# Reordering the TensorE stream around the routing queries: an earlier projection matmul, query passes split by operand part, and per-head waits before tile 1's key scores

A Trainium2 kernel in raw Bass, reviewed for correctness before it was run.

## The reference

~~~python
import math
import jax, jax.numpy as jnp
from jax import lax
import numpy as np
D_MODEL = 1024
BATCH = 1
SEQ = 512
DEPTH = 1
N_MEM = 256
HEAD_DIM = 64
SSD_HEADS = 6
SSD_WIDTH = SSD_HEADS * HEAD_DIM
SSD_GROUPS = 2
SSD_STATE = 64
SSD_CONV = 4
SSD_CHUNK = 128
SSD_CONV_CH = SSD_WIDTH + 2 * SSD_GROUPS * SSD_STATE
SB_HEADS = 6
SB_WIDTH = SB_HEADS * HEAD_DIM
SB_BLOCK = 128
MEM_HEADS = 4
MEM_WIDTH = MEM_HEADS * HEAD_DIM
D_MIX = SSD_WIDTH + SB_WIDTH + MEM_WIDTH
IN_SPLITS = [SSD_WIDTH, SSD_CONV_CH, SSD_HEADS, SB_WIDTH, SB_WIDTH, SB_WIDTH, MEM_WIDTH]
D_IN = sum(IN_SPLITS)
PEER_HEADS = 8
PEER_NKEYS = 128
PEER_EXPERTS = PEER_NKEYS * PEER_NKEYS
PEER_DKEY = 128
PEER_TOPK = 16
PEER_BLOCK = 128
EPS = 1e-6
kernel_name = "hymba_ssd_stickbreak_peer_trunk"
def rmsnorm(x, g):
    xf = x.astype(jnp.float32)
    y = xf * lax.rsqrt(jnp.mean(xf * xf, axis=-1, keepdims=True) + EPS)
    return (y * g.astype(jnp.float32)).astype(x.dtype)
def causal_depthwise_conv(x, w, b):
    k_w, ch = w.shape
    y = lax.conv_general_dilated(
        x, w.astype(x.dtype)[:, None, :], window_strides=(1,), padding=[(k_w - 1, 0)],
        dimension_numbers=("NWC", "WIO", "NWC"), feature_group_count=ch)
    return y + b.astype(x.dtype)
def ssd_scan(xh, dt, a, bm, cm):
    bsz, seqlen, nh, hp = xh.shape
    ns = bm.shape[-1]
    q = SSD_CHUNK
    nc = seqlen // q
    xdt = (xh * dt[..., None]).reshape(bsz, nc, q, nh, hp)
    adt = (dt * a).reshape(bsz, nc, q, nh)
    bm = bm.reshape(bsz, nc, q, nh, ns)
    cm = cm.reshape(bsz, nc, q, nh, ns)
    a_cs = jnp.cumsum(adt, axis=2)
    seg = a_cs[:, :, :, None, :] - a_cs[:, :, None, :, :]
    causal = jnp.tril(jnp.ones((q, q), dtype=bool))[None, None, :, :, None]
    lmat = jnp.exp(jnp.where(causal, seg, -jnp.inf))
    y_diag = jnp.einsum("bclhn,bcshn,bclsh,bcshp->bclhp", cm, bm, lmat, xdt)
    decay_s = jnp.exp(a_cs[:, :, -1:, :] - a_cs)
    states = jnp.einsum("bclhn,bclh,bclhp->bchpn", bm, decay_s, xdt)
    chunk_decay = jnp.exp(a_cs[:, :, -1, :])
    def step(h, inp):
        s_c, d_c = inp
        return h * d_c[:, :, None, None] + s_c, h
    h0 = jnp.zeros((bsz, nh, hp, ns), dtype=jnp.float32)
    _, h_in = lax.scan(step, h0, (jnp.swapaxes(states, 0, 1), jnp.swapaxes(chunk_decay, 0, 1)))
    h_in = jnp.swapaxes(h_in, 0, 1)
    y_off = jnp.einsum("bclhn,bchpn,bclh->bclhp", cm, h_in, jnp.exp(a_cs))
    return (y_diag + y_off).reshape(bsz, seqlen, nh, hp)
def ssd_mixer(u_z, u_xbc, u_dt, conv_w, conv_b, dt_bias, a_log, d_skip, norm_g):
    bsz, seqlen, _ = u_z.shape
    xbc = jax.nn.silu(causal_depthwise_conv(u_xbc, conv_w, conv_b))
    xs, bs, cs = jnp.split(xbc, [SSD_WIDTH, SSD_WIDTH + SSD_GROUPS * SSD_STATE], axis=-1)
    rep = SSD_HEADS // SSD_GROUPS
    xh = xs.reshape(bsz, seqlen, SSD_HEADS, HEAD_DIM).astype(jnp.float32)
    bm = jnp.repeat(bs.reshape(bsz, seqlen, SSD_GROUPS, SSD_STATE), rep, axis=2).astype(jnp.float32)
    cm = jnp.repeat(cs.reshape(bsz, seqlen, SSD_GROUPS, SSD_STATE), rep, axis=2).astype(jnp.float32)
    dt = jax.nn.softplus(u_dt.astype(jnp.float32) + dt_bias.astype(jnp.float32))
    a = -jnp.exp(a_log.astype(jnp.float32))
    y = ssd_scan(xh, dt, a, bm, cm) + xh * d_skip.astype(jnp.float32)[:, None]
    y = y.reshape(bsz, seqlen, SSD_WIDTH)
    return rmsnorm(y * jax.nn.silu(u_z.astype(jnp.float32)), norm_g)
def stick_breaking_attention(q, k, v):
    bsz, seqlen, nh, dh = q.shape
    q = jnp.transpose(q, (0, 2, 1, 3))
    k = jnp.transpose(k, (0, 2, 1, 3))
    v = jnp.transpose(v, (0, 2, 1, 3))
    scale = dh ** -0.5
    outs = []
    for i in range(seqlen // SB_BLOCK):
        start = i * SB_BLOCK
        end = start + SB_BLOCK
        qb = q[:, :, start:end]
        kp = k[:, :, :end]
        vp = v[:, :, :end]
        z = jnp.einsum("bhqd,bhkd->bhqk", qb, kp).astype(jnp.float32) * scale
        strict = jnp.arange(end)[None, :] < jnp.arange(start, end)[:, None]
        log_beta = jax.nn.log_sigmoid(z)
        log_keep = jnp.where(strict, jax.nn.log_sigmoid(-z), 0.0)
        suffix = lax.cumsum(log_keep, axis=3, reverse=True) - log_keep
        w = jnp.where(strict, jnp.exp(log_beta + suffix), 0.0)
        outs.append(jnp.einsum("bhqk,bhkd->bhqd", w.astype(vp.dtype), vp))
    out = jnp.concatenate(outs, axis=2)
    return jnp.transpose(out, (0, 2, 1, 3)).reshape(bsz, seqlen, nh * dh)
def memory_cross_attention(q, mk, mv, qg, kg):
    bsz, seqlen, nh, dh = q.shape
    q = rmsnorm(q, qg)
    mk = rmsnorm(mk, kg)
    s = jnp.einsum("bshd,bmhd->bhsm", q, mk).astype(jnp.float32) * (dh ** -0.5)
    p = jax.nn.softmax(s, axis=-1)
    o = jnp.einsum("bhsm,bmhd->bshd", p.astype(mv.dtype), mv)
    return o.reshape(bsz, seqlen, nh * dh)
def peer_ffn(h, wq, keys, u_tab, v_tab):
    bsz, seqlen, d = h.shape
    t = bsz * seqlen
    hf = h.reshape(t, d)
    q = (hf @ wq).reshape(t, PEER_HEADS, 2, PEER_DKEY // 2)
    scores = jnp.einsum("thcd,hcnd->thcn", q, keys).astype(jnp.float32)
    s_top, i_top = lax.top_k(scores, PEER_TOPK)
    cand = s_top[:, :, 0, :, None] + s_top[:, :, 1, None, :]
    cand_idx = i_top[:, :, 0, :, None] * PEER_NKEYS + i_top[:, :, 1, None, :]
    best, pos = lax.top_k(cand.reshape(t, PEER_HEADS, PEER_TOPK * PEER_TOPK), PEER_TOPK)
    eidx = jnp.take_along_axis(cand_idx.reshape(t, PEER_HEADS, PEER_TOPK * PEER_TOPK), pos, axis=-1)
    gates = jax.nn.softmax(best, axis=-1)
    def block(args):
        xb, ib, gb = args
        act = jax.nn.gelu(jnp.einsum("thkd,td->thk", u_tab[ib], xb).astype(jnp.float32), approximate=False)
        w = (gb * act).astype(xb.dtype)
        return jnp.einsum("thk,thkd->td", w, v_tab[ib])
    nb = t // PEER_BLOCK
    out = lax.map(block, (hf.reshape(nb, PEER_BLOCK, d),
                          eidx.reshape(nb, PEER_BLOCK, PEER_HEADS, PEER_TOPK),
                          gates.reshape(nb, PEER_BLOCK, PEER_HEADS, PEER_TOPK)))
    return out.reshape(bsz, seqlen, d)
def setup_inputs(seed: int = 0) -> dict:
    key = jax.random.key(seed)
    ks = jax.random.split(key, 24)
    f32 = jnp.float32
    L = DEPTH
    def nrm(k, shape, scale):
        return jax.random.normal(k, shape, dtype=f32) * scale
    def gain(k, shape):
        return 1.0 + 0.05 * jax.random.normal(k, shape, dtype=f32)
    dt0 = jnp.exp(jax.random.uniform(ks[5], (L, SSD_HEADS), dtype=f32,
                                     minval=math.log(1e-3), maxval=math.log(1e-1)))
    dt_bias = dt0 + jnp.log(-jnp.expm1(-dt0))
    a_log = jnp.log(jax.random.uniform(ks[6], (L, SSD_HEADS), dtype=f32, minval=1.0, maxval=16.0))
    return {
        "x": nrm(ks[0], (BATCH, SEQ, D_MODEL), 1.0),
        "mem": nrm(ks[1], (BATCH, N_MEM, D_MODEL), 1.0),
        "norm1_g": gain(ks[2], (L, D_MODEL)),
        "w_in": nrm(ks[3], (L, D_MODEL, D_IN), D_MODEL ** -0.5),
        "conv_w": nrm(ks[4], (L, SSD_CONV, SSD_CONV_CH), SSD_CONV ** -0.5),
        "conv_b": nrm(ks[7], (L, SSD_CONV_CH), 0.02),
        "dt_bias": dt_bias,
        "a_log": a_log,
        "d_skip": gain(ks[8], (L, SSD_HEADS)),
        "ssd_norm_g": gain(ks[9], (L, SSD_WIDTH)),
        "sb_out_g": gain(ks[10], (L, SB_WIDTH)),
        "mem_norm_g": gain(ks[11], (L, D_MODEL)),
        "w_mem_kv": nrm(ks[12], (L, D_MODEL, 2 * MEM_WIDTH), D_MODEL ** -0.5),
        "mq_norm_g": gain(ks[13], (L, HEAD_DIM)),
        "mk_norm_g": gain(ks[14], (L, HEAD_DIM)),
        "mem_out_g": gain(ks[15], (L, MEM_WIDTH)),
        "w_out": nrm(ks[16], (L, D_MIX, D_MODEL), D_MIX ** -0.5),
        "norm2_g": gain(ks[17], (L, D_MODEL)),
        "peer_wq": nrm(ks[18], (L, D_MODEL, PEER_HEADS * PEER_DKEY), D_MODEL ** -0.5),
        "peer_keys": nrm(ks[19], (L, PEER_HEADS, 2, PEER_NKEYS, PEER_DKEY // 2), (PEER_DKEY // 2) ** -0.5),
        "peer_u": nrm(ks[20], (L, PEER_EXPERTS, D_MODEL), D_MODEL ** -0.5),
        "peer_v": nrm(ks[21], (L, PEER_EXPERTS, D_MODEL), PEER_HEADS ** -0.5),
    }
def reference(x, mem, norm1_g, w_in, conv_w, conv_b, dt_bias, a_log, d_skip, ssd_norm_g,
              sb_out_g, mem_norm_g, w_mem_kv, mq_norm_g, mk_norm_g, mem_out_g, w_out,
              norm2_g, peer_wq, peer_keys, peer_u, peer_v):
    bsz, seqlen, _ = x.shape
    split_pts = list(np.cumsum(IN_SPLITS)[:-1])
    for l in range(DEPTH):
        h = rmsnorm(x, norm1_g[l])
        proj = h @ w_in[l]
        u_z, u_xbc, u_dt, q_sb, k_sb, v_sb, q_mem = jnp.split(proj, split_pts, axis=-1)
        y_ssd = ssd_mixer(u_z, u_xbc, u_dt, conv_w[l], conv_b[l], dt_bias[l], a_log[l],
                          d_skip[l], ssd_norm_g[l])
        hs = (bsz, seqlen, SB_HEADS, HEAD_DIM)
        y_sb = stick_breaking_attention(q_sb.reshape(hs), k_sb.reshape(hs), v_sb.reshape(hs))
        y_sb = rmsnorm(y_sb, sb_out_g[l])
        mem_kv = rmsnorm(mem, mem_norm_g[l]) @ w_mem_kv[l]
        mk, mv = jnp.split(mem_kv, 2, axis=-1)
        mhs = (bsz, N_MEM, MEM_HEADS, HEAD_DIM)
        y_mem = memory_cross_attention(q_mem.reshape(bsz, seqlen, MEM_HEADS, HEAD_DIM),
                                       mk.reshape(mhs), mv.reshape(mhs), mq_norm_g[l], mk_norm_g[l])
        y_mem = rmsnorm(y_mem, mem_out_g[l])
        y = jnp.concatenate([y_ssd.astype(x.dtype), y_sb.astype(x.dtype), y_mem.astype(x.dtype)], axis=-1) @ w_out[l]
        x = x + y.astype(x.dtype)
        h2 = rmsnorm(x, norm2_g[l])
        x = x + peer_ffn(h2, peer_wq[l], peer_keys[l], peer_u[l], peer_v[l]).astype(x.dtype)
    return x
_drawn_inputs = setup_inputs
def setup_inputs(seed=0):
    import zlib
    import numpy as np
    out = dict(_drawn_inputs(seed))
    spreads = {}
    factors = {'conv_b': 3.287}
    for name, (base, spread) in spreads.items():
        noise = np.random.default_rng([zlib.crc32(name.encode()), seed]).standard_normal(out[name].shape)
        drawn = base * np.exp(spread * noise) if base else spread * noise
        out[name] = __import__('jax').numpy.asarray(drawn.astype(out[name].dtype))
    for name, factor in factors.items():
        out[name] = (out[name] * factor).astype(out[name].dtype)
    return out
~~~

## The kernel before

This version passed the check below.

Parts that the change does not touch are left out, as marked.

~~~python
from contextlib import ExitStack
import numpy as np
import concourse.bass as bass
from concourse import mybir
F32 = mybir.dt.float32
F32R = mybir.dt.float32r
U32 = mybir.dt.uint32
ALU = mybir.AluOpType
ACT = mybir.ActivationFunctionType
AX = mybir.AxisListType
P = 128
D = 1024
DC = D // P
T = 512
NT = T // P
M = 256
MT = M // P
HD = 64
SSD_H, SSD_G, CONV = 6, 2, 4
HPG = SSD_H // SSD_G
SSD_W = SSD_H * HD
CONV_CH = SSD_W + 2 * SSD_G * HD
SC, CC = SSD_W // P, CONV_CH // P
SB_H, SB_W = 6, 384
MEM_H, MEM_W = 4, 256
EPS = 1e-6
PH = 8
NK = 128
TOPK = 16
HK = PH * TOPK
NE = NK * NK
TG = P
TD = T - TG
DT = TD // P
NEG = -3.0e38
CHUNKS = ([("xbc", SSD_W + P * i) for i in range(CC)]
# ... lines 37 to 41 left out
CHUNK_OF, LAST_USE = {}, []
# ... lines 43 to 46 left out
DT_COL, V_COL = SSD_W + CONV_CH, SSD_W + CONV_CH + SSD_H + 2 * SB_W
VD = SB_W + SSD_H
SPLIT = [n for n, (kind, _) in enumerate(CHUNKS) if n >= 2 and kind in ("xbc", "q", "k", "z", "qm")]
RING = 8
T0_BANKS, TURN_BANKS = (5, 6), (7, 0)
PASSES = NK // 4
UR = 8
ROUTE_AT = [0, 0, 36, 72]
ROUTE_U, ROUTE_DOTS = 18, 8
HOT_AT = [20, 56, 92]
REST_AT = 108
EARLY_DOTS = 4
SPLIT_HEADS = 2
WQ_EARLY = 3
WIDE, NARROW = [4, 5, 5, 4, 5], [3, 4, 4, 3, 4]
TICK_WORK = 4 * WIDE + [6] + NARROW + [0] + NARROW + [0, 3, 2, 9, 9, 10, 2, 10, 9, 9]
TICKS = len(TICK_WORK)
PAIR_AT = [sum(TOPK // (b + 1) for b in range(a)) for a in range(TOPK)]
PAIRS = PAIR_AT[-1] + 1
SOFT_TICK = 33
AHEAD = 2
FIRST_DOWN = 113
CHUNK_T = 32
CPT = P // CHUNK_T
CHUNKS_G = TD // CHUNK_T
# ... lines 72 to 75 left out
SOFT_AT = [lowered_at(t, SOFT_TICK) + 1 for t in range(NT)]
LAST_U = [0, 4, 8, 14, 20, PASSES]
SB_N = 1280
SB_AT = (0, 512, 1024, 896)
SB_PART = {"A": slice(0, 512), "B": slice(512, 1024), "C": slice(1024, 1280)}
SB_KEYS = {"A": (0,), "B": (1, 3), "C": (2,)}
STEPS = [("ssd", 0, 0), ("mem", 0, 0), ("sv", 2, 0), ("st", 0, 0), ("mem", 0, 1), ("ssd", 0, 1), ("mem", 0, 2),
# ... lines 83 to 87 left out
def step_jobs(kind, c, t):
    if kind == "ssd":
        return [f"{a}{t}" for a in ("tr", "cb", "dec", "segA", "segB", "ea") if not (a == "ea" and t == 0)]
    if kind == "st":
        return [f"st{t}"] if t < NT - 1 else []
# ... lines 93 to 99 left out
PROJ = [("Z", 0), "q1", "k1", "q2", ("K", 0), "k2", ("K", 1), "z0", ("V", 0), ("Z", 1), "z1", "z2", "qm0", ("K", 2), "qm1",
        ("K", 3), "ssqm", "mk0", ("V", 1), ("Z", 2), "mk1", "rowm", "mv0", "mv1", ("K", 4), "mkss0", "mkss1", "qmss", ("K", 5)]
JOBS = (["xbc0", "xbc1", "xbc2", "ssqx", "xbc3", "rowx", "xbc4"] + [f"v{t}" for t in range(NT)] + ["q0", "k0"]
# ... lines 103 to 105 left out
JOB = {name: n for n, name in enumerate(JOBS)}
def trunk(nc, xT_d, x_d, memT_d, wch_d, wv_d, par_d, dtb_d, alog_d, g2row_d, wout_d, wq_d, keys_d,
          uT_d, u_d, v_d, out_d):
    gates_d = nc.dram_tensor("gates_scratch", [P, CHUNKS_G, NK, CHUNK_T], F32).ap()
    acts_d = nc.dram_tensor("acts_scratch", [NK, P, TD], F32).ap()
    x1_d = nc.dram_tensor("x1_scratch", [P, NT, D], F32).ap()
    ctx = ExitStack()
    with ctx:
        def sem(name):
            return ctx.enter_context(nc.semaphore(name))
        def sb(name, shape, dt=F32, where=ctx):
            return where.enter_context(nc.sbuf_tensor(name, shape, dt))
        psum = ctx.enter_context(nc.psum_tensor("psum", [P, 8, 512], F32))
        def at(kib, name, shape, dt=F32):
            with ExitStack() as place:
                if kib:
                    place.enter_context(nc.sbuf_tensor(f"below_{name}", [P, int(kib * 256)], F32))
                return place.enter_context(nc.sbuf_tensor(name, shape, dt))
# ... lines 124 to 168 left out
        pq0, h2T0 = at(9, "pq0", [P, PH, P]), at(180, "h2T0", [P, DC, P])
        hhi, hlo = at(127, "hhi", [P, DC, TD], F32R), at(139, "hlo", [P, DC, TD], F32R)
        urow = [at(151 + 4 * k if k < 6 else 195 + 4 * (k - 6), f"urow{k}", [P, D])[:] for k in range(UR)]
        pqT, act_s = at(45, "pqT", [P, PH, TD]), at(57, "act_s", [P, 4, TD])
# ... lines 173 to 226 left out
        def _(sp):
# ... lines 228 to 278 left out
            for i in range(NK - 4):
# ... lines 280 to 286 left out
                k, now = divmod(i - FIRST_DOWN, 3)
                if now == 0 and 0 <= k < 4:
                    if k == 0:
                        sp.wait_ge(s["g_full"], 16 * DT + 2)
# ... lines 291 to 300 left out
            def turn(q, last):
                for r in range(8):
                    if last and r >= 4:
                        return
                    k = r % 4
# ... lines 306 to 309 left out
                    load_a(k, 8 * q + (r + 4))
                    if k == 3 and not last:
                        load_g(r // 4, 2 * q + (r // 4 + 2))
            for n, (a, b) in enumerate(zip(LAST_U, LAST_U[1:])):
# ... lines 314 to 317 left out
                with sp.Fori(a // 2, min(b, PASSES - 2) // 2) as q:
                    turn(q, False)
            turn(PASSES // 2 - 1, True)
            sp.dma_start(x1b, x1_d).then_inc(s["x_in"], 16)
# ... lines 322 to 388 left out
        def _(pe):
# ... lines 390 to 416 left out
            def channels(name, n, rhs, width):
                if n in SPLIT:
# ... lines 419 to 421 left out
                    for c in range(DC):
                        mm(o, bhi[i % 4][:, c, :], xhi[:, c, :], c == 0, False)
                        mm(o, bhi[i % 4][:, c, :], xlo[:, c, :], False, False)
                    pe.wait_ge(s["blo_ready"], i + 1)
                    for c in range(DC):
                        last = mm(o, wringlo[:, n % RING, c, :], xhi[:, c, :], False, c == DC - 1)
                    done(last, name)
                    return
# ... lines 430 to 444 left out
            def x_tokens(t):
                o = job(f"v{t}")[:, 0:VD]
                pe.wait_ge(s["vwlo_ready"], 1)
                for l_, r_ in ((xhi, vwhi), (xlo, vwhi), (xhi, vwlo)):
                    for c in range(DC):
                        last = mm(o, l_[:, c, t * P:(t + 1) * P], r_[:, c, :], l_ is xhi and r_ is vwhi and c == 0,
                                  r_ is vwlo and c == DC - 1)
                done(last, f"v{t}")
            def x_channels(kind, i):
# ... lines 454 to 465 left out
            def logits(c):
# ... lines 467 to 469 left out
                for p in SB_PART:
                    both = [job(f"sz{2 * c + e}{p}") for e in range(2)]
                    a = 0
                    for j in SB_KEYS[p]:
                        n = T - j * P
                        for e in range(2):
                            r_ = slice(HD * e, HD * (e + 1))
                            mm(both[e][:, a:a + n], kT[r_, c, j * P:(j + 1) * P], qT[r_, c, j * P:T], True, False)
                        for e in range(2):
                            last = mm(both[e][:, a:a + P], identr[:], maskr[:], False, True)
                            if j == SB_KEYS[p][-1]:
                                done(last, f"sz{2 * c + e}{p}")
                        a += n
            def kept(h):
                pe.wait_ge(s["nklo_ready"], h + 1)
                def twice(o, a, n, which, b, first, last):
                    mm(o[:, a:a + n], which[:], nkhi[:, b:b + n], first, False)
                    return mm(o[:, a:a + n], which[:], nklo[:, b:b + n], False, last)
                o = job(f"sk{h}A")
                twice(o, 0, 512, from_onr, 0, True, False)
                twice(o, 128, 384, onesr, 512, False, False)
                twice(o, 256, 256, onesr, 1024, False, False)
                done(twice(o, 384, 128, onesr, 896, False, True), f"sk{h}A")
                o = job(f"sk{h}B")
                twice(o, 0, 512, from_onr, 512, True, False)
                twice(o, 128, 256, onesr, 1024, False, False)
                done(twice(o, 256, 128, onesr, 896, False, True), f"sk{h}B")
                o = job(f"sk{h}C")
                twice(o, 0, 256, from_onr, 1024, True, False)
                done(twice(o, 128, 128, onesr, 896, False, True), f"sk{h}C")
            def values(c):
                o = job(f"sv{c}")
# ... lines 502 to 605 left out
                    pe.wait_ge(s["pn_ready"], n + 1)
                    for e in range(2):
                        for m in range(MT):
                            last = nc.tensor.transpose(o[:, (2 * e + m) * P:(2 * e + m + 1) * P],
                                                       pr[n % 3][:, e, m * P:(m + 1) * P], ident[:])
                    done(last, f"pT{c}{u}")
            def mem_values(c):
                o = job(f"ym{c}")
                freed(pe, f"pT{c}{NT - 1}")
                for m in range(MT):
                    for e in range(2):
                        last = mm(o[HD * e:HD * (e + 1), :], mvrow[:, m, HD * (2 * c + e):HD * (2 * c + e + 1)],
                                  pT[:, e, m, :], m == 0, m == MT - 1)
                done(last, f"ym{c}")
            pe.wait_ge(s["silu_done"], CC)
            pe.wait_ge(s["mem_scaled"], DC + 2)
            freed(pe, f"mv{MT - 1}")
            def sum_heads():
                o = job("sbss")
                for i in range(SC):
                    pe.wait_ge(s["sqs_ready"], i + 1)
                    last = mm(o, ones[:], sqs[:, i, :], i == 0, i == SC - 1)
                done(last, "sbss")
            def mixed(i):
                if i == 0:
                    pe.wait_ge(s["m_ready"], NT)
                    pe.wait_ge(s["cdec_ready"], NT - 1)
                    freed(pe, f"st{NT - 2}")
                o = job(f"y{i}")
                pair = [(2 * i + e, HD * e) for e in range(2)]
                for t in range(NT):
                    for h, a in pair:
                        last = mm(o[a:a + HD, t * P:(t + 1) * P], xn[:, t, HD * h:HD * (h + 1)], lm[:, t, h, :], True, t == 0)
                    for h, a in pair if t else ():
                        r_ = slice(HD * (h // HPG), HD * (h // HPG + 1))
                        last = mm(o[a:a + HD, t * P:(t + 1) * P], state[r_, t, h % HPG, :], cdec[r_, t, h % HPG, :], False, True)
                done(last, f"y{i}")
            for kind, c, t in STEPS:
                if kind == "ssd":
                    ssd(t)
                elif kind == "st":
                    new_state(t)
                elif kind == "mem":
                    memory(c, t)
                elif kind == "ym":
                    mem_values(c)
                elif kind == "sv":
                    values(c)
                elif kind == "sn":
                    sum_heads()
                elif kind == "y":
                    mixed(c)
            o = job("ssqym")
            for i in range(2):
                pe.wait_ge(s["sqym_ready"], i + 1)
                last = mm(o, ones[:], sq[:, i, :], i == 0, i == 1)
            done(last, "ssqym")
            o = job("ssqy")
            for i in range(SC):
                pe.wait_ge(s["sqy_ready"], i + 1)
                last = mm(o, ones[:], cin[:, i, 0:T], i == 0, i == SC - 1)
            done(last, "ssqy")
            def all_freed(b):
                pe.wait_ge(job_free[b], len([n for n in range(len(JOBS)) if n % 8 == b]))
            def t0_bank(e):
                if e >= 2:
                    pe.wait_ge(s["t0_free"], e - 1)
                return psum[:, T0_BANKS[e % 2], :]
            order = (3, 4, 5, 6, 7, 0, 1, 2)
            def project(n, channels_):
                t, half = divmod(n, 2)
                o = t0_bank(n) if n < 2 else psum[:, 1 + (n - 2) % 4, :]
                if n >= 6:
                    pe.wait_ge(s["x1_ready"], n - 3)
                for c in channels_:
                    if n < 2 and c == 6:
                        pe.wait_ge(s["ymem_ready"], 2)
                    if n < 2 and c == 0:
                        pe.wait_ge(s["ymix_ready"], SC)
                    last = mm(o, ymix[:, c, t * P:(t + 1) * P], wout[:, c, half * 512:(half + 1) * 512],
                              c == order[0], c == order[-1])
                if channels_[-1] == order[-1]:
                    last.then_inc(s["o_full"], 1)
            def turn0(half):
                pe.wait_ge(s["h2row_ready"], 1)
                o = t0_bank(2 + half)
                for i in range(4):
                    c = 4 * half + i
                    last = nc.tensor.transpose(o[:, i * P:(i + 1) * P], h2row[:, 0, c * P:(c + 1) * P], ident[:])
                last.then_inc(s["h2t0_full"], 1)
            def queries0(part):
                o = t0_bank(4 + part)
                if part == 0:
                    pe.wait_ge(s["t0_free"], 4)
                    pe.wait_ge(s["wq_in"], 16)
                for h in range(4 * part, 4 * part + 4):
                    for c in range(DC):
                        last = mm(o[:, (h % 4) * P:(h % 4 + 1) * P], wq[:, c, h * P:(h + 1) * P],
                                  h2T0[:, c, :], c == 0, c == DC - 1)
                last.then_inc(s["pq0_full"], 1)
            def key_scores0(half):
                both = [t0_bank(6 + 2 * half + c) for c in range(2)]
                if half == 0:
                    pe.wait_ge(s["tables_in"], 32)
                for h in range(4 * half, 4 * half + 4):
                    for c in range(2):
                        r_ = slice(HD * c, HD * (c + 1))
                        last = mm(both[c][:, (h % 4) * P:(h % 4 + 1) * P], pq0[r_, h, :], keysT[r_, h, :])
                        if h % 4 == 3:
                            last.then_inc(s["sco_full"], 1)
            def turn(t):
                pe.wait_ge(s["h2row_ready"], t + 1)
                for half in range(2):
                    m = 2 * (t - 1) + half
                    if m >= 2:
                        pe.wait_ge(s["hlo_ready"], m - 1)
                    for i in range(4):
                        c = 4 * half + i
                        last = nc.tensor.transpose(psum[:, TURN_BANKS[half], i * P:(i + 1) * P],
                                                   h2row[:, 1, c * P:(c + 1) * P], ident[:])
                    last.then_inc(s["h2t_full"], 1)
            pe.wait_ge(s["wout_in"], 16)
            pe.wait_ge(s["sbmix_ready"], SC)
            all_freed(T0_BANKS[0])
            project(0, order[:3])
            all_freed(T0_BANKS[1])
            project(1, order[:3])
            project(0, order[3:])
            project(1, order[3:])
            for b in range(8):
                if b not in T0_BANKS:
                    all_freed(b)
            project(2, order)
            turn0(0)
            turn0(1)
            queries0(0)
            queries0(1)
            project(3, order[:1])
            key_scores0(0)
            project(3, order[1:3])
            key_scores0(1)
            project(3, order[3:])
            project(4, order)
            project(5, order)
            turn(1)
            project(6, order)
            turn(2)
            project(7, order)
            def queries_high(h, columns):
                out, hi = psum[:, 4 + h % 4, columns], wq_parts(h)[0]
                pe.wait_ge(s["wqhi_ready"], h + 1)
                for c in range(DC):
                    mm(out, hi[:, c, :], hhi[:, c, columns], c == 0, False)
                    mm(out, hi[:, c, :], hlo[:, c, columns], False, False)
            def queries_low(h, columns):
                out, lo = psum[:, 4 + h % 4, columns], wq_parts(h)[1]
                pe.wait_ge(s["wqlo_ready"], h + 1)
                for c in range(DC):
                    last = mm(out, lo[:, c, :], hhi[:, c, columns], False, c == DC - 1)
                return last
            first_two, third = slice(0, 2 * P), slice(2 * P, TD)
            pe.wait_ge(s["hlo_ready"], 4)
            pe.wait_ge(s["x1_ready"], 6)
            pe.wait_ge(s["t0_free"], 10)
            queries_high(0, first_two)
            queries_low(0, first_two)
            queries_high(1, first_two)
            turn(3)
            queries_low(1, first_two)
            pe.wait_ge(s["x1_ready"], 2 * NT)
            def key_scores(t):
                pe.wait_ge(s["sco_ready"], 4 * t)
                if t > 1:
                    pe.wait_ge(s["g_free"], 16 * (t - 2) + 2)
                for h in range(PH):
                    for c in range(2):
                        r_ = slice(HD * c, HD * (c + 1))
                        last = mm(psum[:, 4 + 2 * c + h // 4, (h % 4) * P:(h % 4 + 1) * P],
                                  pqT[r_, h, (t - 1) * P:t * P], keysT[r_, h, :])
                        if h % 4 == 3:
                            last.then_inc(s["sco_full"], 1)
            def up(k, i):
                pe.wait_ge(s["uhi_ready"], i + 1)
                pe.wait_ge(s["act_ready"], i + 1)
                out = psum[:, k % 2, 0:TD]
                for c in range(DC):
                    mm(out, uhi[:, k, c, :], hhi[:, c, :], c == 0, False)
                    mm(out, uhi[:, k, c, :], hlo[:, c, :], False, False)
                pe.wait_ge(s["u_split"], i + 1)
                for c in range(DC):
                    last = mm(out, ulo[:, k, c, :], hhi[:, c, :], False, c == DC - 1)
                last.then_inc(s["p1_done"], 1)
            def turned(tt):
                pe.wait_ge(s["routed_ready"], tt + 2)
                if tt:
                    pe.wait_ge(s["rT_ready"], tt)
                for i in range(3):
                    last = nc.tensor.transpose(psum[:, 2, i * P:(i + 1) * P], routed[:, i, :], ident[:])
                last.then_inc(s["rT_full"], 1)
            def gates(tt, q, n):
                k, a = n % 2, HOT_AT[tt] // 4
                step = 4 * q + (16 * tt - 4 * a + n + 1)
                pe.wait_ge(s["hot_compared"], 8 * q + 2 * (16 * tt - 4 * a + n + 1))
                pe.wait_ge(s["hotB_ready"], step)
                pe.wait_ge(s["g_free"], step)
                for i in range(8):
                    last = mm(psum[:, 4 + 2 * k + i // 4, (i % 4) * P:(i % 4 + 1) * P], hotB[:, k, i, :], hotA[:, k, i, :])
                last.then_inc(s["g_full"], 1)
            def ups(a, b):
                if a // 4 < b // 4:
                    with pe.Fori(a // 4, b // 4) as q:
                        for k in range(4):
                            up(k, 4 * q + k)
                for i in range(b // 4 * 4, b):
                    up(i % 4, i)
            pe.sem_inc(s["g_full"], 2)
            pe.sem_inc(s["p1_done"], 4)
            pe.wait_ge(s["hlo_ready"], 6)
            for h in range(PH):
                if h >= 4:
                    pe.wait_ge(s["pq_ready"], h - 3)
                columns = third if h < SPLIT_HEADS else slice(0, TD)
                queries_high(h, columns)
                queries_low(h, columns).then_inc(s["pq_full"], 1)
            pe.wait_ge(s["pq_ready"], PH)
            key_scores(1)
            for t in range(1, NT):
                a, h = ROUTE_AT[t], HOT_AT[t - 1]
                if t < NT - 1:
                    ups(a, h - 4)
                    key_scores(t + 1)
                    ups(h - 4, h - 2)
                else:
                    ups(a, h - 2)
                turned(t - 1)
                up((h - 2) % 4, h - 2)
                up((h - 1) % 4, h - 1)
                pe.wait_ge(s["sco_ready"], 4 * min(t + 2, NT))
                with pe.Fori(h // 4, h // 4 + 4) as q:
                    for k in range(4):
                        gates(t - 1, q, k)
                        up(k, 4 * q + k)
            ups(REST_AT, NK - 4)
            pe.wait_ge(s["g_free"], 16 * DT + 2)
            pe.wait_ge(s["zero_ready"], 1)
            for b in range(2, 8):
                mm(psum[:, b, :], zr[:, 0:P], zr[:])
            pe.sem_inc(s["p2_done"], 4)
            def down(k, i):
                pe.wait_ge(s["v_split"], i + 1)
                pe.wait_ge(s["w_ready"], i + 5)
                for t in range(DT):
                    for l_, r_ in ((whi, vhi), (whi, vlo), (wlo, vhi)):
                        for half in range(2):
                            last = nc.tensor.matmul(psum[:, 2 + 2 * t + half, :], l_[:, k, t * P:(t + 1) * P],
                                                    r_[:, k, half * 512:(half + 1) * 512], start=False, stop=True,
                                                    skip_group_check=True)
                    last.then_inc(s["p2_done" if t == DT - 1 else "tile_done"], 1)
            for n, (a, b) in enumerate(zip(LAST_U, LAST_U[1:])):
                if n < 4:
                    up(n, NK - 4 + n)
                with pe.Fori(a, b) as q:
                    for k in range(4):
                        down(k, 4 * q + k)
        @block.scalar
        def _(act):
            a_ = nc.scalar.activation
            link = chain(act, s["achain"])
            def exp_ln_tables():
                act.preload_act_table_set("natural_log_exp_and_others")
            def upper_chunks(*which):
                for i in which:
                    n = SPLIT[i]
                    act.wait_ge(w_in[n % RING], 16 * (n // RING + 1))
                    if i >= 4:
                        full(act, LAST_USE[SPLIT[i - 4]])
                    a_(bhi[i % 4], wring[:, n % RING], ACT.Copy).then_inc(s["bhi_ready"], 1)
            exp_ln_tables()
            for c in range(DC):
                act.wait_ge(s["xg_ready"], c + 1)
                a_(xhi[:, c, :], xg[:, c, :], ACT.Copy).then_inc(s["xhi_ready"], 1)
            for c in range(DC):
                act.wait_ge(s["head_in" if c < 2 else f"xT_in{c // 2 * 2}"], 32 if c < 2 else 16)
                if c >= 2:
                    act.wait_ge(s["sq_used"], c - 1)
                a_(sq[:, c % 2, :], xT[:, c, :], ACT.Square).then_inc(s["sq_ready"], 1)
            upper_chunks(0, 1)
            act.wait_ge(s["wv_in"], 16)
            act.wait_ge(s["sq_ready"], DC)
            a_(vwhi[:], wv[:], ACT.Copy).then_inc(s["vwhi_ready"], 1)
            upper_chunks(2, 3)
            act.wait_ge(s["consts"], 1)
            full(act, "ssqx")
            link(a_(rsB[:], bank("ssqx"), ACT.Ln, scale=1.0 / D, bias=eps[:, 0:1]))
            free(a_(rsB[:], rsB[:], ACT.Exp, scale=-0.5), "ssqx")
            full(act, "rowx")
            free(a_(rowr[:, 0:NT], bank("rowx")[:, 0:NT], ACT.Copy), "rowx")
            def x_tokens(t):
                full(act, f"v{t}")
                if t == 0:
                    freed(act, "rowx")
                o = bank(f"v{t}")
                a_(vrow[:, t, :], o[:, 0:SB_W], ACT.Copy, scale=rowr[:, t:t + 1]).then_inc(s["vrow_ready"], 1)
                act.wait_ge(s["vrow_ready"], t + 1)
                free(a_(dts[:, 0, t, :], o[:, SB_W:VD], ACT.Copy, scale=rowr[:, t:t + 1]), f"v{t}")
            upper_chunks(4, 5, 6)
            for t in range(NT):
                x_tokens(t)
            act.wait_ge(s["wdt_in"], 32)
            a_(alog[:], alog[:], ACT.Exp).then_inc(s["dtp"], 1)
            act.wait_ge(s["dt_ready"], 1)
            link(a_(dts[:, 2], dts[:, 1], ACT.Exp, scale=-1.0))
            a_(dts[:, 2], dts[:, 2], ACT.Ln, bias=1.0).then_inc(s["dtp"], 1)
            for i in range(CC):
                act.wait_ge(s["conv_ready"], i + 1)
                a_(xcT[:, i, :], xcT[:, i, :], ACT.Silu).then_inc(s["silu_done"], 1)
            exp_ln_tables()
            for out, in_, scale in ((from_onr, from_on, 1.0), (onesr, ones, 1.0), (identr, ident, 1.0),
                                    (maskr, from_on, -2.0 ** 30)):
                a_(out[:], in_[:], ACT.Copy, scale=scale).then_inc(s["sb_consts"], 1)
            def front(c):
                if c:
                    full(act, f"sv{c - 1}")
                    act.wait_ge(s["nklo_ready"], 2 * c)
                for p, cols in SB_PART.items():
                    for e in range(2):
                        name = f"sz{2 * c + e}{p}"
                        full(act, name)
                        o = bank(name)[:, 0:cols.stop - cols.start]
                        a_(zs[:, e, cols], o, ACT.Copy, scale=HD ** -0.5).then_inc(s["zs_ready"], 1)
                        free(a_(nk[:, e, cols], o, ACT.Abs, scale=HD ** -0.5), name)
                for e in range(2):
                    for p in SB_PART:
                        freed(act, f"sz{2 * c + e}{p}")
                    link(a_(nk[:, e, :], nk[:, e, :], ACT.Exp, scale=-1.0))
                    a_(nk[:, e, :], nk[:, e, :], ACT.Ln, bias=1.0).then_inc(s["lk_ready"], 1)
            def upper_nk(h):
                act.wait_ge(s["nk_ready"], h + 1)
                if h:
                    full(act, f"sk{h - 1}C")
                a_(nkhi[:], nk[:, h % 2, :], ACT.Copy).then_inc(s["nkhi_ready"], 1)
            def weights(h):
                for p in SB_PART:
                    freed(act, f"sk{h}{p}")
                a_(zs[:, h % 2, :], zs[:, h % 2, :], ACT.Exp).then_inc(s["sb_w"], 1)
            upper_chunks(7, 8)
            front(0)
            upper_nk(0)
            upper_chunks(9, 10)
            upper_nk(1)
            weights(0)
            upper_chunks(11, 12)
            weights(1)
            act.wait_ge(s["memT_in"], 16)
            full(act, "ssqx")
            for c in range(DC):
                a_(sqm[c], memT[:, c, :], ACT.Square).then_inc(s["memsq_ready"], 1)
            upper_chunks(13)
            front(1)
            upper_nk(2)
# ... lines 966 to 1052 left out
            for kind, c, t in STEPS:
# ... lines 1054 to 1064 left out
                elif kind == "zs":
                    gates_silu()
                elif kind == "y" and c == 0:
                    square_head_pair(2)
                elif kind == "y":
# ... lines 1070 to 1088 left out
            def turned0(half):
                act.wait_ge(s["h2t0_full"], half + 1)
                a_(h2T0[:, 4 * half:4 * half + 4, :], t0_bank(2 + half).rearrange("p (c l) -> p c l", c=4),
                   ACT.Copy).then_inc(s["t0_free"], 1)
            def queries0(part):
                act.wait_ge(s["pq0_full"], part + 1)
                a_(pq0[:, 4 * part:4 * part + 4, :], t0_bank(4 + part).rearrange("p (h l) -> p h l", h=4),
                   ACT.Copy).then_inc(s["t0_free"], 1)
            def key_scores0(i):
# ... lines 1098 to 1103 left out
            def upper_h2(m):
                t, half = 1 + m // 2, m % 2
                act.wait_ge(s["h2t_full"], m + 1)
                a_(hhi[:, 4 * half:4 * half + 4, (t - 1) * P:t * P], psum[:, TURN_BANKS[half], :].rearrange("p (c l) -> p c l", c=4),
                   ACT.Copy).then_inc(s["hhi_ready"], 1)
            def upper_wq(h):
                if h >= WQ_EARLY + 2:
# ... lines 1111 to 1116 left out
            for h in range(WQ_EARLY):
                upper_wq(h)
            for part in range(2):
                queries0(part)
            for i in range(4):
                key_scores0(i)
# ... lines 1123 to 1167 left out
            def stage_gates(n):
                k, c = n % 2, n // 4
                act.wait_ge(s["g_full"], n + 3)
                if n % 4 == 0 and c >= 2:
                    act.wait_ge(gate_stored[c % 2], 16 * (c // 2))
                by_key = psum[:, 4 + 2 * k:6 + 2 * k, :].rearrange("p b (t i) -> p i (b t)", t=4)
                a_(stage[c % 2][:, :, 8 * (n % 4):8 * (n % 4) + 8], by_key, ACT.Copy).then_inc(s["g_free"], 1)
            for h in range(PH):
                act.wait_ge(s["pq_full"], h + 1)
                a_(pqT[:, h, :], psum[:, 4 + h % 4, 0:TD], ACT.Copy).then_inc(s["pq_ready"], 1)
                if WQ_EARLY + 2 <= h + 2 < PH:
                    upper_wq(h + 2)
# ... lines 1180 to 1225 left out
        def _(dve):
# ... lines 1227 to 1275 left out
            link(v.tensor_tensor(dts[:, 0], dts[:, 0], dtb[:].unsqueeze(1).broadcast_to([P, NT, SSD_H]), ALU.add))
            v.scalar_tensor_tensor(dts[:, 1], dts[:, 0], -1.0, dts[:, 0], ALU.mult, ALU.max).then_inc(s["dt_ready"], 1)
            dve.wait_ge(s["dtp"], 2)
            link(v.scalar_tensor_tensor(dts[:, 3], dts[:, 0], 0.0, dts[:, 2], ALU.max, ALU.add))
            v.scalar_tensor_tensor(dts[:, 4], dts[:, 3], -1.0, alog[:].unsqueeze(1).broadcast_to([P, NT, SSD_H]),
                                   ALU.mult, ALU.mult).then_inc(s["dt_ready"], 1)
# ... lines 1282 to 1284 left out
            def not_kept(h):
                dve.wait_ge(s["zs_ready"], 6 * (h // 2) + 6)
                dve.wait_ge(s["lk_ready"], h + 1)
                v.scalar_tensor_tensor(nk[:, h % 2, :], zs[:, h % 2, :], 0.0, nk[:, h % 2, :], ALU.max,
                                       ALU.add).then_inc(s["nk_ready"], 1)
            def lower_nk(h):
# ... lines 1291 to 1405 left out
            def memory(c, t):
                n = NT * c + t
                if t < NT:
                    full(dve, f"sc{c}{t}")
                    link(v.tensor_reduce(mstat[:, 0, n, :], bank(f"sc{c}{t}").rearrange("p (e m) -> p e m", e=2), AX.X, ALU.max))
                    v.scalar_tensor_tensor(mstat[:, 1, n, :], mstat[:, 0, n, :], -1.0, rq[:, 4 * t + 2 * c:4 * t + 2 * c + 2],
                                           ALU.mult, ALU.mult).then_inc(s["smax_ready"], 1)
# ... lines 1413 to 1473 left out
            def lower_h2(m):
                t, half = 1 + m // 2, m % 2
                dve.wait_ge(s["hhi_ready"], m + 1)
                part = slice(4 * half, 4 * half + 4), slice((t - 1) * P, t * P)
                v.tensor_tensor(hlo[:, part[0], part[1]], psum[:, TURN_BANKS[half], :].rearrange("p (c l) -> p c l", c=4),
                                hhi[:, part[0], part[1]].bitcast(F32), ALU.subtract).then_inc(s["hlo_ready"], 1)
            def lower_wq(h):
                dve.wait_ge(s["wqhi_ready"], h + 1)
                hi, lo = wq_parts(h)
                v.tensor_tensor(lo, wq[:, :, h * P:(h + 1) * P], hi.bitcast(F32), ALU.subtract).then_inc(s["wqlo_ready"], 1)
            def lower_u(k, i):
                dve.wait_ge(s["uhi_ready"], i + 1)
# ... lines 1486 to 1534 left out
            def top16(t, pairs):
                link(*[v.max(val[:, 0:8], row) for row, val, at_ in pairs])
                between(t)
                link(*[v.max_index(at_[:, 0:8], val[:, 0:8], row) for row, val, at_ in pairs])
                between(t)
                link(*[v.match_replace(row, val[:, 0:8], row, NEG) for row, val, at_ in pairs])
                between(t)
                link(*[v.max(val[:, 8:16], row) for row, val, at_ in pairs])
                between(t)
                link(*[v.max_index(at_[:, 8:16], val[:, 8:16], row) for row, val, at_ in pairs])
# ... lines 1545 to 1657 left out
            def down(q):
                for r in range(UR):
                    k, i = r % 4, UR * q + r
                    if not (isinstance(q, int) and i == NK - 1):
                        weights((k + 1) % 4, i + 1, 2 * q + (r + 1) // 4 + 1, (r + 1) // 4 % 2, q + (r + 1) // 8 + 1)
                    dve.wait_ge(s["vhi_ready"], i + 1)
# ... lines 1664 to 1690 left out
_NAMES = ["xT", "x", "memT", "chunks", "wv", "par", "dtb", "alog", "g2row", "wout", "wq", "keys", "uT", "u", "v"]
def kernel(x, mem, norm1_g, w_in, conv_w, conv_b, dt_bias, a_log, d_skip, ssd_norm_g, sb_out_g, mem_norm_g,
# ... lines 1693 to 1702 left out
    data = {
# ... lines 1704 to 1706 left out
        "par": np.concatenate([
# ... lines 1708 to 1710 left out
            by_channel(f(mem_out_g)), by_channel(np.tile(f(mq_norm_g), 2)), by_channel(np.tile(f(mk_norm_g), 2)), pad], axis=1),
# ... lines 1712 to 1716 left out
    }
    nc = bacc.Bacc("TRN2", target_bir_lowering=False, num_devices=1)
    arrays, args = {}, []
    for name in _NAMES:
        a = np.ascontiguousarray(data[name])
        arrays[f"in_{name}"] = a
        args.append(nc.dram_tensor(f"in_{name}", a.shape, mybir.dt.from_np(a.dtype), kind="ExternalInput").ap())
    args.append(nc.dram_tensor("out_0", (T, D), F32, kind="ExternalOutput").ap())
# ... lines 1725 to 1728 left out
~~~

## The change

The change aims to remove TensorE stalls between the output projection and the routing key scores. One matmul of `project(3, ...)` moves ahead of `queries0` to fill the wait for the transposed tile. `queries_high` runs every `hhi` product before the `hlo` products, so the last token tile can start once its upper half is ready. The single wait for all eight copied queries before `key_scores(1)` becomes per-head waits, so the first scores start while the last queries are still being copied out.

~~~diff
--- before.py
+++ after.py
@@ -737,11 +737,11 @@
                     all_freed(b)
             project(2, order)
             turn0(0)
             turn0(1)
+            project(3, order[:1])
             queries0(0)
             queries0(1)
-            project(3, order[:1])
             key_scores0(0)
             project(3, order[1:3])
             key_scores0(1)
             project(3, order[3:])
@@ -753,11 +753,13 @@
             project(7, order)
             def queries_high(h, columns):
                 out, hi = psum[:, 4 + h % 4, columns], wq_parts(h)[0]
                 pe.wait_ge(s["wqhi_ready"], h + 1)
-                for c in range(DC):
-                    mm(out, hi[:, c, :], hhi[:, c, columns], c == 0, False)
-                    mm(out, hi[:, c, :], hlo[:, c, columns], False, False)
+                for part, ready in ((hhi, "hhi_ready"), (hlo, "hlo_ready")):
+                    if columns == third and h == 0:
+                        pe.wait_ge(s[ready], 6)
+                    for c in range(DC):
+                        mm(out, hi[:, c, :], part[:, c, columns], part is hhi and c == 0, False)
             def queries_low(h, columns):
                 out, lo = psum[:, 4 + h % 4, columns], wq_parts(h)[1]
                 pe.wait_ge(s["wqlo_ready"], h + 1)
                 for c in range(DC):
@@ -777,8 +779,10 @@
                 pe.wait_ge(s["sco_ready"], 4 * t)
                 if t > 1:
                     pe.wait_ge(s["g_free"], 16 * (t - 2) + 2)
                 for h in range(PH):
+                    if t == 1:
+                        pe.wait_ge(s["pq_ready"], max(h + 1, PH // 2 + 1 + h // 4 * 3))
                     for c in range(2):
                         r_ = slice(HD * c, HD * (c + 1))
                         last = mm(psum[:, 4 + 2 * c + h // 4, (h % 4) * P:(h % 4 + 1) * P],
                                   pqT[r_, h, (t - 1) * P:t * P], keysT[r_, h, :])
@@ -819,16 +823,14 @@
                 for i in range(b // 4 * 4, b):
                     up(i % 4, i)
             pe.sem_inc(s["g_full"], 2)
             pe.sem_inc(s["p1_done"], 4)
-            pe.wait_ge(s["hlo_ready"], 6)
             for h in range(PH):
                 if h >= 4:
                     pe.wait_ge(s["pq_ready"], h - 3)
                 columns = third if h < SPLIT_HEADS else slice(0, TD)
                 queries_high(h, columns)
                 queries_low(h, columns).then_inc(s["pq_full"], 1)
-            pe.wait_ge(s["pq_ready"], PH)
             key_scores(1)
             for t in range(1, NT):
                 a, h = ROUTE_AT[t], HOT_AT[t - 1]
                 if t < NT - 1:
~~~

## The check

The check is the build for the chip, then a run in the instruction-level simulator with its race detector on. The run must end, and the outputs must be finite and agree with the reference within bounds. The ways it can end:

A. it passes
B. a data race: two accesses to the same memory (SBUF, PSUM or DRAM) that nothing orders, a PSUM bank conflict among them
C. a semaphore race: a wait that different increments can meet, or an increment or clear that is not ordered with a wait and can change what the wait sees
D. deadlock or hang: instructions wait on each other for ever, whether the build finds the cycle, the simulator stops, or the run times out
E. NaN or inf turns up in an output or on the way
F. wrong values: finite, but they differ from the reference by more than the check allows
G. a read of memory that was never written or still holds another tile's data, or an access out of bounds
H. the build refuses the kernel: no space, an operand or instruction that the hardware rules do not allow, or a check of the builder such as low-precision accumulation
I. the chip stops the program with an error

## The review, before the run

**Moved `project(3, order[:1])`.** It writes bank 1 + (3-2)%4 = 2. All banks outside `T0_BANKS` were passed through `all_freed(b)` before `project(2, order)`. `queries0` and `key_scores0` use only banks 5 and 6. The mixed inputs were already waited for before and in `project(0)` and `project(1)`. The group opens with `c == order[0]`, nothing else writes bank 2 before it closes, and `o_full` still rises only at the last channel. Safe.

**`queries_high`.** `part is hhi and c == 0` gives exactly one start per group, and `queries_low` still closes it. `third` is bound before the first call. `columns == third and h == 0` holds once, in the main loop. `hhi_ready` and `hlo_ready` each reach 6 (three tiles, two halves), so neither wait can hang. Head 1's third tile follows head 0's waits in program order. The early `first_two` calls remain behind `hlo_ready` 4. The third-tile start clears written-bits of bank 4 or 5, but the `first_two` group there is already complete. Safe.

**Removed `hlo_ready` wait of 6.** It also protected banks 7 and 0, the targets of `turn(3)`. Head 3, which uses bank 7, and `up(0)`, which uses bank 0, both come after head 0's new wait for `hlo_ready` 6. Safe.

**Numerics.** Only the order of fp32 accumulation changes. A flipped top-k choice is possible but unlikely.

**`key_scores(1)` against the query copies.** ScalarE reads head h from `psum[:, 4 + h % 4, 0:TD]` and then raises `pq_ready`:

- bank 4: heads 0 and 4, free at `pq_ready` 5
- bank 5: heads 1 and 5, free at 6
- bank 6: heads 2 and 6, free at 7
- bank 7: heads 3 and 7, free at 8

Key scores write `psum[:, 4 + 2 * c + h // 4, ...]`. For h = 0..3 that is bank 4 with c = 0 and bank 6 with c = 1. For h = 4..7 it is banks 5 and 7.

The new wait is `max(h + 1, PH // 2 + 1 + h // 4 * 3)`: 5 for h = 0..3 and 8 for h = 4..7. The value 5 covers `pqT` for those heads and frees bank 4. It does not free bank 6, which needs 7. At h = 0, c = 1, TensorE may write columns 0:128 of bank 6 while ScalarE has yet to read columns 0:384 of that bank for head 6.

Other possible orderings do not close this:

- `sco_ready` 4 belongs to the four tile-0 key scores, whose ScalarE work precedes this loop.
- `g_free` is waited on only for t > 1.
- The loop's own wait at h = 7 is `pq_ready` 4.
- `wqhi_ready` 8 comes from `upper_wq(7)`, issued after head 5's copy. This proves copies through head 5 only.
- `pq_full` orders TensorE before ScalarE, which is the wrong direction.

So head 6's copy and the first c = 1 key-score matmul are unordered. Timing probably hides it: head 7 takes 24 matmuls of 384 columns, and the head 6 copy is short. Values may well come out right, but a detector that follows semaphore guarantees should report it. On the chip, the Trainium skill's PSUM page says different engines on one bank and quadrant must be kept apart by semaphores. A minimum of 7 for the first four heads would have been enough.

**Semaphores.** `pq_ready` is raised only by ScalarE, in order, and reaches 8. ScalarE's copies do not depend on `key_scores(1)`, so there is no cycle and no ambiguous increment.

**Least trust:** the value 5 for h < 4, against bank 6.

A 9%, B 85%, C 1%, D 1%, E 0.5%, F 2%, G 1%, H 0.5%, I 0%.

Forecast: B.

## The result

The version failed with a data race.

~~~text
PsumBankConflict: PSUM bank conflict (core 0): PE WRITE(psum) and the earlier Activation READ(psum) both use PSUM bank 6, partitions 0-31, and nothing orders them: the earlier instruction is Activation instruction #241 and engine PE is only synchronized with Activation instructions through #238. Two engines may not access one 2048-byte PSUM bank within the same 32-partition quadrant at the same time, reads included and whether or not their bytes overlap (here partitions 0-127 on Activation and 0-127 on PE): the bank is one single-ported RAM per partition and the hardware does not arbitrate. On trn2 the NEFF runs to completion and NRT reports TRAINIUM_NC_ERROR_TYPE_PSUM_COLLISION (NRT_EXEC_COMPLETED_WITH_ERR, code 1004), a colliding read can return corrupted data and a colliding Activation or DVE write is mostly dropped; measured for every pairing of a PE write, an Activation read or write and a DVE read or write in one block, clean across quadrants and across banks. Order the two with a semaphore wait, or put them on different banks. (neuron-cc's scheduler fences such pairs, in a pass concourse does not run; Tile serializes the accesses to each PSUM bank.)
Prior Instruction I-7190 : ACT Activation wait:S[pq_full]>=7 out=[dt.float32@pqT_set+2304:[[3072, 128], [1, 384]]] in=[dt.float32@psum_set+3072:[[4096, 128], [1, 384]], 0, 1, 0] func=ActivationFunctionType.Copy  update:S[pq_ready]++1
Current Instruction I-4559 :  PE Matmult out=[dt.float32@psum_set+3072:[[4096, 128], [1, 128]]] in=[dt.float32@keysT_set+65536:[[1024, 64], [1, 128]], dt.float32@pqT_set+196608:[[3072, 64], [1, 128]]] start_tensor_calc=True stop_tensor_calc=True tile_size=(64, 128) tile_position=(64, 0) 
~~~

## The repair

A later version passed the same check. Against the failing version:

~~~diff
--- before.py
+++ after.py
@@ -775,19 +775,19 @@
             turn(3)
             queries_low(1, first_two)
             pe.wait_ge(s["x1_ready"], 2 * NT)
             def key_scores(t):
                 pe.wait_ge(s["sco_ready"], 4 * t)
                 if t > 1:
                     pe.wait_ge(s["g_free"], 16 * (t - 2) + 2)
                 for h in range(PH):
                     if t == 1:
-                        pe.wait_ge(s["pq_ready"], max(h + 1, PH // 2 + 1 + h // 4 * 3))
+                        pe.wait_ge(s["pq_ready"], PH - 1 + h // 4)
                     for c in range(2):
                         r_ = slice(HD * c, HD * (c + 1))
                         last = mm(psum[:, 4 + 2 * c + h // 4, (h % 4) * P:(h % 4 + 1) * P],
                                   pqT[r_, h, (t - 1) * P:t * P], keysT[r_, h, :])
                         if h % 4 == 3:
                             last.then_inc(s["sco_full"], 1)
             def up(k, i):
                 pe.wait_ge(s["uhi_ready"], i + 1)
                 pe.wait_ge(s["act_ready"], i + 1)
~~~

## Why

**The fault.** The failing version removed one wait before tile 1's key scores, `key_scores(1)`: `pe.wait_ge(s["pq_ready"], PH)`, which is a wait for 8. It put a smaller wait inside the head loop:

`pe.wait_ge(s["pq_ready"], max(h + 1, PH // 2 + 1 + h // 4 * 3))`

For h = 0..3 this gives 5, and for h = 4..7 it gives 8.

`pq_ready` counts ScalarE's copies in order. The copy of head h reads `psum[:, 4 + h % 4, 0:TD]`, so bank 4 is last read by head 4 (count 5), bank 5 by head 5 (6), bank 6 by head 6 (7) and bank 7 by head 7 (8). The key scores write `psum[:, 4 + 2 * c + h // 4, ...]`, which for h = 0..3 is bank 4 at c = 0 and bank 6 at c = 1. The value 5 frees bank 4 only; bank 6 needs 7.

**The message, read against the code.**

- The earlier instruction waits `S[pq_full]>=7`, and `act.wait_ge(s["pq_full"], h + 1)` makes that head 6. Its output offset 2304 is 6 × 384, and its input offset 3072 is 6 × 512, bank 6.
- The later instruction writes 128 columns at offset 3072. Its `pqT` offset 196608 is 64 × 3072, so it starts at partition 64 and head 0. `keysT` offset 65536 is 64 × 1024, the same partition. This is h = 0, c = 1, t = 1, the second key-score matmul.

TensorE issues head 6's query group, then head 7's, then waits for `sco_ready` 4 and `pq_ready` 5, writes bank 4, and writes bank 6. None of the waits shown on that path covers head 6's copy. `pq_full` orders the queries before the copy, not the copy before the next write.

The two accesses share more than a bank. The copy reads columns 0:384, and the first key-score write into bank 6 takes columns 0:128 of it.

**The repair.** The one changed line waits for `PH - 1 + h // 4`: 7 for h = 0..3 and 8 for h = 4..7. Seven proves that head 6 has been copied, and so that banks 4 and 6 are free and `pqT` for heads 0..3 is written. The second half is unchanged at 8, which covers banks 5 and 7. This is a real ordering between the reader and the writer, so it cures the fault and does not merely silence the check. The first four heads can still start before head 7's copy is finished.

**Not involved.** The moved `project(3, order[:1])`, the split of `queries_high` into an `hhi` pass and an `hlo` pass, and the replacement of the single wait for `hlo_ready` 6 all remain in the version that passed.

**Not settled.** The message says TensorE is synchronized through Activation #238 and names #241. Which instruction is #238 cannot be counted out, because parts of `upper_wq` and the lines after it are left out. The message does not say whether the two accesses overlapped in time in the simulator, and no output values from the failing version are shown.

## On a chip

It is a real hazard: the Trainium skill's PSUM page says a TensorE write and a ScalarE access to one bank and quadrant at the same time raise PSUM_COLLISION (status 1004) and that colliding reads return wrong data, and here the write could also replace query columns not yet copied. Whether the two would meet on a chip is not run; by the code, head 7's 24 matmuls lie between head 6's query group and the key scores, which probably lets the copy finish first, but no semaphore guarantees it.

## The review in hindsight

The review named the fault, the letter and the exact pair: head 6's copy out of bank 6 against the matmul at h = 0, c = 1, columns 0:128.

The deciding step was to list, bank by bank, the `pq_ready` count that frees each one, and then to list the banks that the key scores write at each h and c. Setting 5 beside the 7 that bank 6 needs exposed the gap. The review then looked for another order and closed `sco_ready`, `g_free`, the wait inside the query loop, `wqhi_ready` and `pq_full` one by one. Its proposed minimum of 7 for the first four heads is the value the repair uses.

It also kept two questions apart: whether the timing hides the overlap, and whether a semaphore forbids it. That is why it put B well above F and A. Its clearances of the moved projection and the split query passes are consistent with the repaired version, which keeps both.

The printed evidence shows no real flaw.

## What to carry to other kernels

When one full wait is split into smaller waits per step, work out for each step both what it reads and every PSUM bank it writes, and take the largest count any of them needs. A count that covers the inputs may still leave an output bank in the hands of a slower reader. Where producer and consumer map heads to banks by different formulas, such as `4 + h % 4` and `4 + 2 * c + h // 4`, write both maps out with numbers. Long work in between is not an ordering; between the accesses of two engines, the race detector asks for a semaphore.
